# A change to a kernel

A Trainium2 kernel in Tile. Each change is traced through the code before it is run; then its result is given, and at the end why.

## The inputs

From the reference program:

~~~python
D_MODEL = 1024
BATCH = 1
SEQ = 256
DEPTH = 2
BRANCH_WIDTH = D_MODEL // 2
N_BRANCHES = 3
A_HEAD_DIM = 64
A_HEADS = BRANCH_WIDTH // A_HEAD_DIM
IDX_HEADS = 4
IDX_DIM = 64
INDEX_TOPK = 256
B_HEAD_DIM = 64
B_HEADS = BRANCH_WIDTH // B_HEAD_DIM
C_HEAD_DIM = 128
C_HEADS = BRANCH_WIDTH // C_HEAD_DIM
CONV_WIDTH = 4
DELTA_CHUNK = 64
Q_BLOCK = 128
ROPE_THETA = 500000.0
ROT_DIM = A_HEAD_DIM // 4
FFN_DIM = 2 * D_MODEL
NORM_EPS = 1e-6
L2_EPS = 1e-6
IN_SIZES = (
    A_HEADS * A_HEAD_DIM,
    A_HEAD_DIM,
    A_HEAD_DIM,
    IDX_HEADS * IDX_DIM,
    IDX_DIM,
    IDX_HEADS,
    3 * BRANCH_WIDTH,
    B_HEADS,
    3 * BRANCH_WIDTH,
    BRANCH_WIDTH,
    C_HEADS,
    C_HEADS,
    N_BRANCHES * D_MODEL,
)
IN_DIM = 7636
kernel_name = 'hybrid_dsa_fox_gdn_macaron'
_drawn_inputs = setup_inputs
def setup_inputs(seed: int = 0) -> dict:
    key = jax.random.key(seed)
    ks = jax.random.split(key, 24)
    f32 = jnp.float32
    def nrm(k, shape, scale):
        return jax.random.normal(k, shape, f32) * scale
    def gain(k, shape):
        return 1.0 + 0.02 * jax.random.normal(k, shape, f32)
    dt = jnp.exp(jax.random.uniform(ks[10], (DEPTH, C_HEADS), f32, np.log(0.001), np.log(0.1)))
    return {
        'x': nrm(ks[0], (BATCH, SEQ, D_MODEL), 1.0),
        'ffn1_norm': gain(ks[1], (DEPTH, D_MODEL)),
        'ffn1_w_in': nrm(ks[2], (DEPTH, D_MODEL, 2 * FFN_DIM), D_MODEL ** -0.5),
        'ffn1_w_out': nrm(ks[3], (DEPTH, FFN_DIM, D_MODEL), FFN_DIM ** -0.5),
        'mix_norm': gain(ks[4], (DEPTH, D_MODEL)),
        'w_in': nrm(ks[5], (DEPTH, D_MODEL, IN_DIM), D_MODEL ** -0.5),
        'b_gate': nrm(ks[6], (DEPTH, N_BRANCHES * D_MODEL), 0.1),
        'b_forget': 3.0 + nrm(ks[7], (DEPTH, B_HEADS), 0.5),
        'conv_w': nrm(ks[8], (DEPTH, CONV_WIDTH, 3 * BRANCH_WIDTH), CONV_WIDTH ** -0.5),
        'a_log': jnp.log(jax.random.uniform(ks[9], (DEPTH, C_HEADS), f32, 1.0, 16.0)),
        'dt_bias': dt + jnp.log(-jnp.expm1(-dt)),
        'delta_norm': gain(ks[11], (DEPTH, C_HEAD_DIM)),
        'w_branch_a': nrm(ks[12], (DEPTH, BRANCH_WIDTH, D_MODEL), BRANCH_WIDTH ** -0.5),
        'w_branch_b': nrm(ks[13], (DEPTH, BRANCH_WIDTH, D_MODEL), BRANCH_WIDTH ** -0.5),
        'w_branch_c': nrm(ks[14], (DEPTH, BRANCH_WIDTH, D_MODEL), BRANCH_WIDTH ** -0.5),
        'w_out': nrm(ks[15], (DEPTH, D_MODEL, D_MODEL), D_MODEL ** -0.5),
        'ffn2_norm': gain(ks[16], (DEPTH, D_MODEL)),
        'ffn2_w_in': nrm(ks[17], (DEPTH, D_MODEL, 2 * FFN_DIM), D_MODEL ** -0.5),
        'ffn2_w_out': nrm(ks[18], (DEPTH, FFN_DIM, D_MODEL), FFN_DIM ** -0.5),
        'final_norm': gain(ks[19], (D_MODEL,)),
    }
def setup_inputs(seed=0):
    import zlib
    import numpy as np
    out = dict(_drawn_inputs(seed))
    spreads = {}
    factors = {'ffn1_norm': 2.71, 'delta_norm': 5.07, 'ffn2_norm': 4.522, 'final_norm': 2.841}
    for name, (base, spread) in spreads.items():
        noise = np.random.default_rng([zlib.crc32(name.encode()), seed]).standard_normal(out[name].shape)
        drawn = base * np.exp(spread * noise) if base else spread * noise
        out[name] = jnp.asarray(drawn.astype(out[name].dtype))
    for name, factor in factors.items():
        out[name] = (out[name] * factor).astype(out[name].dtype)
    return out
~~~

## The kernel

This version passes the check below. Parts that the changes do not touch are left out, as marked.

~~~python
from contextlib import ExitStack
import numpy as np
import concourse.bass as bass
import concourse.tile as tile
from concourse import mybir
from concourse._compat import with_exitstack
F32 = mybir.dt.float32
F32R = mybir.dt.float32r
AF = mybir.ActivationFunctionType
OP = mybir.AluOpType
AX = mybir.AxisListType
P = 128
D = 1024
T = 256
KD = D // P
DEPTH = 2
FFN = 2 * D
BW = D // 2
CD = 128
EPS = 1e-6
L2_EPS = 1e-6
NEG = -1e30
GONE = -3e38
TOPK = T // 4
UK = 2
UN = 512
SCOLS = 468
S_IQ, S_IK, S_AK, S_AV, S_IW, S_BF, S_CB, S_CA = 0, 256, 320, 384, 448, 452, 460, 464
LEVELS = (16,)
C_ID, C_TRI, C_MASK, C_MASKT, C_LVL = 0, 128, 384, 640, 768
C_ROPE = C_LVL + 128 * len(LEVELS)
C_SEL = C_ROPE + 32
C_D16 = C_SEL + 10
C_O16 = C_D16 + 128
C_E16 = C_O16 + 128
N_CONST = C_E16 + 16
P_NORM, P_CONV = 0, 24
N_PAR = 72
R_DN, R_ALOG, R_DT, R_BF = 0, 128, 132, 136
N_ROW = 144
LOG1P = [1.0 / (2 * i + 1) for i in range(9)]
CP = 0.6
CADD = 1
SEQ = (("g", 0), ("g", 1), ("b", 0), ("g", 2), ("b", 1), ("b", 2))
PACE = 0.6
OFF = 1000
EOFF = 1000
GD = 3.0
LIM = 3.0
class Engine:
    def __init__(self, emit, engine, fixed, per):
        self.emit, self.engine, self.fixed, self.per, self.t = emit, engine, fixed, per, 0.0
    def __getattr__(self, name):
        f = getattr(self.engine, name)
        def call(*args, **kw):
            aps = [a for a in (*args, *kw.values()) if hasattr(a, "shape")]
            n = max(int(np.prod(a.shape[1:])) for a in aps)
# ... lines 58 to 68 left out
class Emit:
# ... lines 70 to 77 left out
        self.V = Engine(self, nc.vector, 0.07, 0.00104)
        self.S = Engine(self, nc.scalar, 0.1, 0.00083)
        self.G = Engine(self, nc.gpsimd, 0.1, 0.0022)
        self.tasks = []
        self.raw, self.parts = {}, {}
        self.dma_i = self.split_i = self.used = 0
    def issue_dma(self):
        i = self.dma_i
        if i < len(self.units):
            ap, n = self.units[i]
            r = self.raw_pool.tile([P, UK, UN], F32, name=f"raw{i}", tag="raw")
            self.nc.sync.dma_start(r[:, :, :n], ap)
            self.raw[i] = r
            self.dma_i += 1
    def split(self):
# ... lines 93 to 97 left out
        hi = self.hl_pool.tile([P, UK, UN], F32R, name=f"hi{i}", tag="hi")
        lo = self.hl_pool.tile([P, UK, UN], F32R, name=f"lo{i}", tag="lo")
        with self.tc.high_priority(offset=OFF):
            self.S.activation(hi[:, :, :n], r[:, :, :n], AF.Copy)
            self.V.tensor_tensor(lo[:, :, :n], r[:, :, :n], hi.bitcast(F32)[:, :, :n], op=OP.subtract)
        self.parts[i] = (hi, lo)
        self.split_i += 1
        self.issue_dma()
    def next_unit(self):
        while self.split_i < min(self.used + self.n_hl, len(self.units)):
            self.split()
        self.used += 1
        return self.parts.pop(self.used - 1)
    def mm(self, out, lhsT, rhs, start=True, stop=True, cost=0.218):
        self.nc.tensor.matmul(out, lhsT, rhs, start=start, stop=stop, skip_group_check=True)
        self.t += cost
    def tr(self, out, in_, ident):
        self.nc.tensor.transpose(out, in_, ident)
        self.t += 0.11
    def add(self, gen, rank=0, pace=PACE):
        task = [self.t, gen, self.t, rank, pace]
        self.tasks.append(task)
        self.tasks.sort(key=lambda a: a[3])
        return task
    def run(self, gen):
        task = self.add(gen)
        self.step(task)
        return task
    def step(self, task):
        self.fin, self.chain, self.last = self.t, self.t, None
        try:
            d = next(task[1]) or 0.0
            task[2] = max(task[2], self.fin + 0.25) + d
            task[0] = self.t + task[4] * max(task[2] - self.t, 0.0)
        except StopIteration:
            self.tasks = [a for a in self.tasks if a is not task]
    def live(self, task):
        return any(a is task for a in self.tasks)
    def tick(self):
        for task in list(self.tasks):
            if max(self.V.t, self.S.t) > self.t + self.limit:
                return
            if task[0] <= self.t and self.live(task):
                self.step(task)
    def finish(self, task):
        while self.live(task):
            self.step(task)
    def finish_all(self):
        while self.tasks:
            self.step(min(self.tasks, key=lambda a: a[0]))
@with_exitstack
def trunk_kernel(ctx: ExitStack, tc: tile.TileContext, x, consts, par, rows, bgate, fnorm,
# ... lines 150 to 153 left out
    cp = ctx.enter_context(tc.tile_pool(name="cp", bufs=1))
    rawp = ctx.enter_context(tc.tile_pool(name="rawp", bufs=4))
    hlp = ctx.enter_context(tc.tile_pool(name="hlp", bufs=3))
    wk = ctx.enter_context(tc.tile_pool(name="wk", bufs=2))
    dp = ctx.enter_context(tc.tile_pool(name="dp", bufs=2, space=bass.MemoryType.DRAM))
    ps = ctx.enter_context(tc.tile_pool(name="ps", bufs=4, space=bass.MemoryType.PSUM))
    pa = ctx.enter_context(tc.tile_pool(name="pa", bufs=2, space=bass.MemoryType.PSUM))
    pc = ctx.enter_context(tc.tile_pool(name="pc", bufs=2, space=bass.MemoryType.PSUM))
# ... lines 162 to 178 left out
    E = Emit(tc, rawp, hlp, units, 4, 3)
    V, S, G = E.V, E.S, E.G
    xs = cp.tile([P, 2, D], F32, name="xs")
    for tb in range(2):
        nc.sync.dma_start(xs[:, tb, :], x[tb])
    cst = cp.tile([P, N_CONST], F32, name="cst")
    nc.scalar.dma_start(cst, consts)
    prm = cp.tile([P, DEPTH, N_PAR], F32, name="prm")
    nc.scalar.dma_start(prm, par)
    for _ in range(4):
        E.issue_dma()
    row = cp.tile([P, DEPTH, N_ROW], F32, name="row")
    nc.scalar.dma_start(row, bass.AP(tensor=rows.tensor, offset=rows.offset,
                                     ap=[[0, P], [N_ROW, DEPTH], [1, N_ROW]]))
    ident = cst[:, C_ID:C_ID + P]
    tri1 = cst[:, C_TRI:C_TRI + 2 * P]
    ones = cst[:, C_TRI + P:C_TRI + 2 * P]
    mask = cst[:, C_MASK:C_MASK + 2 * P]
    maskT = cst[:, C_MASKT:C_MASKT + P]
    mhalf = cp.tile([P, 8], F32, name="mhalf")
    V.memset(mhalf, -0.5)
    phalf = cp.tile([P, 8], F32, name="phalf")
    V.memset(phalf, 0.5)
    has_m = any(p == "m" for p, _ in phases)
    if has_m:
        ohr = cp.tile([P, 8], F32R, name="ohr")
        V.tensor_copy(ohr, cst[:, C_SEL + 2:C_SEL + 10])
    def k4(name, dt=F32):
        return wk.tile([P, 1024], dt, name=name, tag="k4", bufs=21)
    def ktiles(name, n):
        return [v3(k4(name, F32R), 4) for _ in range(n)]
    def kt(s, k, n=1):
        return s[k // 4][:, k % 4, :] if n == 1 else s[k // 4][:, k % 4:k % 4 + n, :]
    def kt32(s, k, n=1):
        a = s[k // 4].bitcast(F32)
        return a[:, k % 4, :] if n == 1 else a[:, k % 4:k % 4 + n, :]
    def v3(t, a):
        return t.rearrange("p (a b) -> p a b", a=a)
    def sumsq(ssq, n):
        for tb in range(2):
            sq = wk.tile([P, 512], F32, name="sq", tag="k2", bufs=6)
            S.activation(sq, xs[:, tb, n * 512:(n + 1) * 512], AF.Square,
                                 accum_out=ssq[:, tb, n:n + 1])
    def rms(ssq):
        r = wk.tile([P, 2], F32, name="rstd", tag="rstd", bufs=2)
        V.tensor_tensor(r, ssq[:, :, 0], ssq[:, :, 1], op=OP.add)
        V.tensor_scalar(r, r, 1.0 / D, EPS, op0=OP.mult, op1=OP.add)
        G.tensor_tensor(out=r, in0=r, in1=mhalf[:, :2], op=OP.pow)
        return r
    def x_half(nrm, n, xh, xl, ssq):
        sumsq(ssq, n)
        yield
        for j in range(2):
            pt = (pa if j else pc).tile([P, 2, T], F32, name="xt", tag="s")
# ... lines 233 to 236 left out
            for i in range(2):
# ... lines 238 to 240 left out
                V.scalar_tensor_tensor(kt(xl, k), pt[:, i, :], gain, kt32(xh, k),
                                               op0=OP.mult, op1=OP.subtract)
    def new_xt():
        xh, xl = ktiles("xh", 2), ktiles("xl", 2)
        ssq = wk.tile([P, 2, 2], F32, name="ssq", tag="ssq", bufs=2)
        return xh, xl, ssq
    def form_a(pt, sh, sl, ks, wh, wl, n, first, last):
        for tb in range(2):
            t0 = tb * P
            for i in range(UK):
                k = ks + i
                a, b = first and i == 0, last and i == UK - 1
                E.mm(pt[tb][:, :n], kt(sh, k)[:, t0:t0 + P], wh[:, i, :n], a, False, 0.216)
                E.mm(pt[tb][:, :n], kt(sh, k)[:, t0:t0 + P], wl[:, i, :n], False, False, 0.216)
                E.mm(pt[tb][:, :n], kt(sl, k)[:, t0:t0 + P], wh[:, i, :n], False, b, 0.216)
                E.tick()
    def form_b(pt, sh, sl, ks, wh, wl, first, last):
        for m in range(4):
            o = pt[m // 2][:, (m % 2) * T:(m % 2 + 1) * T]
            m0 = m * P
            for i in range(UK):
                k = ks + i
                a, b = first and i == 0 and m % 2 == 0, last and i == UK - 1
                E.mm(o, wh[:, i, m0:m0 + P], kt(sh, k), a, False, 0.109)
                E.mm(o, wh[:, i, m0:m0 + P], kt(sl, k), False, False, 0.109)
                E.mm(o, wl[:, i, m0:m0 + P], kt(sh, k), False, b, 0.109)
            E.tick()
    def banks(name):
        return [ps.tile([P, 512], F32, name=name, tag="mm") for _ in range(2)]
    def gemm(sh, sl, form, n=UN, need=()):
        pt = banks("pt")
        for u in range(KD // UK):
            wh, wl = E.next_unit()
            for uu, task in need:
                if uu == u:
                    E.finish(task)
            if form == "a":
                form_a(pt, sh, sl, u * UK, wh, wl, n, u == 0, u == KD // UK - 1)
            else:
                form_b(pt, sh, sl, u * UK, wh, wl, u == 0, u == KD // UK - 1)
        return pt
    def ffn_act(pt, c, rs, hh, hl):
        h = []
        for tb in range(2):
            th = wk.tile([P, T], F32, name="th", tag="k1", bufs=5)
            S.activation(th, pt[tb][:, :T], AF.Tanh, scale=rs[:, 2 + tb:3 + tb])
            a = wk.tile([P, T], F32, name="ha", tag="k1", bufs=5)
            V.scalar_tensor_tensor(a, th, 1.0, pt[tb][:, :T], op0=OP.add, op1=OP.mult)
            b = wk.tile([P, T], F32, name="hb", tag="k1", bufs=5)
# ... lines 290 to 292 left out
        tp = (pa if c % 2 else pc).tile([P, 2, T], F32, name="hT", tag="s")
# ... lines 294 to 296 left out
        S.activation(kt(hh, 2 * c, 2), tp, AF.Copy)
        V.tensor_tensor(kt(hl, 2 * c, 2), tp, kt32(hh, 2 * c, 2), op=OP.subtract)
    def norm_gain(i, l):
        return prm[:, l, P_NORM + 8 * i:P_NORM + 8 * (i + 1)]
    def next_norm(pi):
        if pi + 1 < len(phases):
            p, l = phases[pi + 1]
            return norm_gain({"f1": 0, "m": 1, "f2": 2}[p], l)
        return None
    def ffn(pi, st):
# ... lines 307 to 311 left out
        for c in range(8):
            need = [(0, tasks[0]), (2, tasks[1])] if c == 0 else ()
            pt = gemm(xh, xl, "a", need=need)
            if c == 0:
                r = rms(ssq)
                rs = wk.tile([P, 6], F32, name="rs", tag="rs")
# ... lines 318 to 325 left out
                wh, wl = E.next_unit()
                E.finish(htask[u])
                form_a(pt, hh, hl, u * UK, wh, wl, UN, u == 0, u == 7)
            for tb in range(2):
                xn = xs[:, tb, n * 512:(n + 1) * 512]
                V.scalar_tensor_tensor(xn, pt[tb], 0.5, xn, op0=OP.mult, op1=OP.add)
            if nxt is not None:
                ntasks.append(E.run(x_half(nxt, n, new[0], new[1], new[2])))
            else:
                sumsq(new[2], n)
        return (*new, ntasks)
    def k2(name):
        return wk.tile([P, 512], F32, name=name, tag="k2", bufs=6)
    def tiny(name, n, bufs=2):
        return wk.tile([P, n], F32, name=name, tag="t_" + name, bufs=bufs)
    def rows_bc(r, name):
        pt = pa.tile([P, 512], F32, name="bc", tag="s")
        for tb in range(2):
            E.tr(pt[:, tb * P:(tb + 1) * P], r[:, tb:tb + 1].to_broadcast([P, P]), ident)
        o = wk.tile([P, T], F32, name=name, tag=name, bufs=1)
        S.activation(o, pt[:, :T], AF.Copy)
        return o
    def conv_evac(pt, xpad, rbc):
        for j in range(2):
            V.tensor_tensor(xpad[:, 2 * j:2 * j + 2, 3:], v3(pt[j], 2),
                                    rbc[:, None, :].to_broadcast([P, 2, T]), op=OP.mult)
    def conv(xpad, cw, blk, fm):
        f = v3(fm, 4)
        for m in range(4):
            w = lambda i: cw[:, 4 * (blk + m) + i:4 * (blk + m) + i + 1]
            S.activation(f[:, m, :], xpad[:, m, 0:T], AF.Copy, scale=w(0))
            for i in range(1, 4):
# ... lines 358 to 360 left out
        for j in range(2):
            s = slice(j * 512, (j + 1) * 512)
            th = k2("cth")
            S.activation(th, fm[:, s], AF.Tanh)
            V.scalar_tensor_tensor(fm[:, s], th, 1.0, fm[:, s], op0=OP.add, op1=OP.mult)
            yield
    def gates_small(l, sm, gd):
        rw = row[:, l]
        bc = lambda a, b: rw[:, None, a:b].to_broadcast([P, 2, b - a])
        z = tiny("z", 24)
        zv = v3(z, 2)
        V.tensor_tensor(zv[:, :, :8], sm[:, :, S_BF:S_BF + 8], bc(R_BF, R_BF + 8), op=OP.add)
        V.tensor_tensor(zv[:, :, 8:], sm[:, :, S_CA:S_CA + 4], bc(R_DT, R_DT + 4), op=OP.add)
        V.tensor_scalar(zv[:, :, :8], zv[:, :, :8], -1.0, None, op0=OP.mult)
        e = tiny("e", 24)
        V.scalar_tensor_tensor(e, z, -1.0, z, op0=OP.mult, op1=OP.max)
        S.activation(e, e, AF.Exp, scale=-1.0)
        bt = gd["beta"] = tiny("beta", 8)
        S.activation(v3(bt, 2), sm[:, :, S_CB:S_CB + 4], AF.Tanh, scale=0.5)
        ea = tiny("ea", 4)
        S.activation(ea, rw[:, R_ALOG:R_ALOG + 4], AF.Exp)
        V.tensor_scalar(bt, bt, 1.0, 0.5, op0=OP.add, op1=OP.mult)
        s = tiny("s", 24)
        V.tensor_scalar(s, e, 2.0, None, op0=OP.add)
        V.reciprocal(s, s)
        V.tensor_tensor(s, s, e, op=OP.mult)
        s2 = tiny("s2", 24)
        V.tensor_tensor(s2, s, s, op=OP.mult)
        p = tiny("p", 24)
        V.tensor_scalar(p, s2, LOG1P[-1], None, op0=OP.mult)
        for c in LOG1P[-2:0:-1]:
            V.scalar_tensor_tensor(p, p, c, s2, op0=OP.add, op1=OP.mult)
        V.scalar_tensor_tensor(p, p, 1.0, s, op0=OP.add, op1=OP.mult)
        V.tensor_scalar(z, z, 0.0, None, op0=OP.max)
        V.scalar_tensor_tensor(p, p, 2.0, z, op0=OP.mult, op1=OP.add)
        pv = v3(p, 2)
        lf = gd["lf"] = tiny("lf", 256, 1)
        V.tensor_scalar(lf.rearrange("p (t a h) -> p t a h", t=2, a=16),
                                pv[:, :, None, :8].to_broadcast([P, 2, 16, 8]), -1.0, None, op0=OP.mult)
        g = tiny("g", 8)
        V.scalar_tensor_tensor(v3(g, 2), pv[:, :, 8:], -1.0, ea[:, None, :].to_broadcast([P, 2, 4]),
                                       op0=OP.mult, op1=OP.mult)
        yield GD
        pt = pc.tile([P, 512], F32, name="gc", tag="s")
        E.mm(pt[:, 0:8], tri1[:, :P], g, True, True)
        E.mm(pt[:, 8:12], ones, g[:, 0:4], False, True)
        gc, ngc = gd["gc"], gd["ngc"] = tiny("gc", 12), tiny("ngc", 8)
        V.tensor_copy(gc, pt[:, 0:12])
        V.tensor_scalar(ngc, gc[:, :8], -1.0, None, op0=OP.mult)
        eg = gd["eg"] = tiny("eg", 12)
        S.activation(eg, gc, AF.Exp)
        kd = gd["kdec"] = tiny("kdec", 4)
        V.tensor_tensor(kd, gc[:, 8:12], gc[:, 0:4], op=OP.subtract)
        S.activation(kd, kd, AF.Exp)
    def branch_c(l, qkv, gd, hh, hl, need):
# ... lines 416 to 418 left out
        q4, kk4, vv4 = v3(fq, 4), v3(fk, 4), v3(fv, 4)
        ssk = tiny("ssk", 8)
        eT = []
        for t in range(2):
            pt = pc.tile([P, 512], F32, name="gr", tag="s")
            for h in range(4):
                E.tr(pt[:, h * P:(h + 1) * P], gd["gc"][:, 4 * t + h:4 * t + h + 1].to_broadcast([P, P]), ident)
            e = k2("eT")
            V.tensor_tensor(v3(e, 4), v3(pt, 4), maskT[:, None, :].to_broadcast([P, 4, P]), op=OP.add)
            for h in range(4):
                c = 4 * t + h
# ... lines 430 to 432 left out
            yield
        nT, wT = k4("nT"), k4("wT")
        sc = tiny("sc", 8)
        junk = tiny("junk", P)
        for t in range(2):
            for hp in range(2):
                pt = pc.tile([P, 2, 2, P], F32, name="gq", tag="s")
# ... lines 440 to 447 left out
                                                   accum_out=ssk[:, c:c + 1])
                c = 4 * t + 2 * hp
                s = sc[:, c:c + 2]
                V.tensor_scalar(ssk[:, c:c + 2], ssk[:, c:c + 2], L2_EPS, None, op0=OP.add)
                V.reciprocal(s, ssk[:, c:c + 2])
                V.tensor_tensor(s, s, gd["beta"][:, c:c + 2], op=OP.mult)
                for i in range(2):
                    ee = eT[t][:, (2 * hp + i) * P:(2 * hp + i + 1) * P]
                    for j, dst in ((0, nT), (1, wT)):
                        V.scalar_tensor_tensor(dst[:, (c + i) * P:(c + i + 1) * P], pt[:, i, j, :],
                                                       sc[:, c + i:c + i + 1], ee, op0=OP.mult, op1=OP.mult)
                yield
        rk = tiny("rk", 8)
        G.tensor_tensor(out=rk, in0=ssk, in1=phalf, op=OP.pow)
        kdf = tiny("kdf", 4)
        V.tensor_tensor(kdf, gd["kdec"], sc[:, :4], op=OP.mult)
        aq = tiny("aq", 8)
        for t in range(2):
            pt = pc.tile([P, 512], F32, name="qt", tag="s")
            for h in range(4):
                E.tr(pt[:, h * P:(h + 1) * P], q4[:, h, t * P:(t + 1) * P], ident)
            for h in range(4):
                c = 4 * t + h
                S.activation(junk, pt[:, h * P:(h + 1) * P], AF.Square, accum_out=aq[:, c:c + 1])
            yield
        V.tensor_scalar(aq, aq, L2_EPS, CD * EPS, op0=OP.add, op1=OP.mult)
        rv, kd = k4("rv"), k2("kd")
        for t in range(2):
            pt = pc.tile([P, 512], F32, name="vt", tag="s")
            for h in range(4):
                E.tr(pt[:, h * P:(h + 1) * P], vv4[:, h, t * P:(t + 1) * P], ident)
            for h in range(4):
                c = 4 * t + h
                S.activation(rv[:, c * P:(c + 1) * P], pt[:, h * P:(h + 1) * P], AF.Copy,
                                     scale=rk[:, c:c + 1])
            yield
        pt = pc.tile([P, 512], F32, name="kt", tag="s")
        for h in range(4):
            E.tr(pt[:, h * P:(h + 1) * P], kk4[:, h, 0:P], ident)
        for h in range(4):
            S.activation(kd[:, h * P:(h + 1) * P], pt[:, h * P:(h + 1) * P], AF.Copy, scale=kdf[:, h:h + 1])
        yield
        Z, X, T1 = k4("Z"), k4("X"), k4("T1")
        half = lambda a, t: a[:, t * 512:(t + 1) * 512]
        nd, nb, zc = k4("nd"), [k4("nb") for _ in range(2)], tiny("zc", P, 1)
        for t in range(2):
            V.tensor_tensor(v3(half(nd, t), 4), v3(half(nT, t), 4),
                            cst[:, None, C_O16:C_O16 + P].to_broadcast([P, 4, P]), op=OP.mult)
        cp16 = tiny("cp16", P, 1)
        V.tensor_reduce(v3(cp16, 8), nd.rearrange("p (q k r) -> p q r k", q=8, k=8), axis=AX.X, op=OP.add)
        G.tensor_copy(v3(zc, 8), cst[:, None, C_E16:C_E16 + 16].to_broadcast([P, 8, 16]))
        dr = dp.tile([P, P], F32, name="dr", tag="dr")
        nc.sync.dma_start(dr, cp16)
        for i in range(2):
            nc.sync.dma_start(nb[i], bass.AP(tensor=dr.tensor, offset=dr.offset + i * 1024,
                                               ap=[[2048, 8], [0, 16], [1, 1024]]))
        yield 4.0
        zv = v3(zc, 8)
        tmp = tiny("ztmp", P, 1)
        for m in range(15):
            k = 15 - m
            G.tensor_tensor(out=v3(tmp, 8)[:, :, :k], in0=nb[m // 8].rearrange("p (m q r) -> p m q r", m=8, q=8)[:, m % 8, :, m + 1:],
                            in1=zv[:, :, m:m + 1].to_broadcast([P, 8, k]), op=OP.mult)
            G.tensor_tensor(out=zv[:, :, m + 1:], in0=zv[:, :, m + 1:], in1=v3(tmp, 8)[:, :, :k], op=OP.subtract)
            if m % 4 == 3:
                yield
        for t in range(2):
            V.tensor_tensor(half(Z, t).rearrange("p (q k r) -> p q k r", q=4, k=8),
                            zv[:, 4 * t:4 * t + 4, None, :].to_broadcast([P, 4, 8, 16]),
                            cst[:, None, C_D16:C_D16 + P].rearrange("p o (k r) -> p o k r", k=8).to_broadcast([P, 4, 8, 16]),
                            op=OP.mult)
            V.transpose(half(X, t), half(Z, t))
        for t in range(2):
            pt = pc.tile([P, 512], F32, name="t1", tag="s")
            for h in range(4):
                c = 4 * t + h
                E.mm(pt[:, h * P:(h + 1) * P], nT[:, c * P:(c + 1) * P], X[:, c * P:(c + 1) * P])
            V.tensor_tensor(v3(half(T1, t), 4), v3(pt, 4),
                            cst[:, None, C_LVL:C_LVL + P].to_broadcast([P, 4, P]), op=OP.mult)
            yield
        for t in range(2):
            pt = pc.tile([P, 512], F32, name="dz", tag="s")
            for h in range(4):
                c = 4 * t + h
                E.mm(pt[:, h * P:(h + 1) * P], T1[:, c * P:(c + 1) * P], Z[:, c * P:(c + 1) * P])
            V.tensor_tensor(half(Z, t), half(Z, t), pt, op=OP.subtract)
            V.transpose(half(X, t), half(Z, t))
            yield
        nv, xv, zv8, tv = v3(nT, 8), v3(X, 8), v3(Z, 8), v3(T1, 8)
        for b in (32, 64):
            tops = range(0, P, 2 * b)
            for src in range(2):
                for r0 in tops:
                    top, bot = slice(r0, r0 + b), slice(r0 + b, r0 + 2 * b)
                    pt = pc.tile([P, 512], F32, name="lv", tag="s")
# ... lines 543 to 553 left out
            if b == 32:
                pt = pc.tile([P, 512], F32, name="xz", tag="s")
# ... lines 556 to 559 left out
                yield
        vh, o = T1, X
        St = k2("St")
        def solve(t):
            pt = pc.tile([P, 512], F32, name="vh", tag="s")
            for h in range(4):
                c = 4 * t + h
                E.mm(pt[:, h * P:(h + 1) * P], Z[:, c * P:(c + 1) * P], rv[:, c * P:(c + 1) * P])
            S.activation(half(vh, t), pt, AF.Copy)
        def wv(t):
            pt = pc.tile([P, 512], F32, name="wv", tag="s")
            for h in range(4):
                c = 4 * t + h
                E.mm(pt[:, h * P:(h + 1) * P], wT[:, c * P:(c + 1) * P], vh[:, c * P:(c + 1) * P])
            return pt
        solve(0)
        yield
        pt = pc.tile([P, 512], F32, name="st", tag="s")
# ... lines 578 to 580 left out
        pt = wv(0)
        V.tensor_copy(half(o, 0), pt)
        yield
        pt = pc.tile([P, 512], F32, name="ks", tag="s")
        for h in range(4):
            E.mm(pt[:, h * P:(h + 1) * P], kk4[:, h, P:T], St[:, h * P:(h + 1) * P])
        eks = k2("eks")
        for h in range(4):
            S.activation(eks[:, h * P:(h + 1) * P], pt[:, h * P:(h + 1) * P], AF.Copy,
                                 scale=gd["eg"][:, 4 + h:5 + h])
        V.tensor_tensor(half(rv, 1), half(rv, 1), eks, op=OP.subtract)
        pt = pc.tile([P, 512], F32, name="qs", tag="s")
        for h in range(4):
# ... lines 594 to 600 left out
        pt = wv(1)
        V.tensor_tensor(half(o, 1), half(o, 1), pt, op=OP.add)
        so = tiny("so", 8)
        for c in range(8):
            S.activation(junk, o[:, c * P:(c + 1) * P], AF.Square, accum_out=so[:, c:c + 1])
        V.scalar_tensor_tensor(so, so, 1.0 / CD, aq, op0=OP.mult, op1=OP.add)
        G.tensor_tensor(out=so, in0=so, in1=mhalf, op=OP.pow)
# ... lines 608 to 612 left out
        for j in range(2):
            pt = pc.tile([P, 2, T], F32, name="yc", tag="s")
# ... lines 615 to 620 left out
            S.activation(kt(hh, 8 + 2 * j, 2), pt, AF.Copy)
            V.tensor_tensor(kt(hl, 8 + 2 * j, 2), pt, kt32(hh, 8 + 2 * j, 2), op=OP.subtract)
    def rope(t, n0, nh):
        for tb in range(2):
            v = t[:, tb, n0:n0 + 64 * nh].rearrange("p (h d) -> p h d", d=64)
            x1, x2 = v[:, :, 0:8], v[:, :, 8:16]
            c = cst[:, None, C_ROPE + 8 * tb:C_ROPE + 8 * tb + 8].to_broadcast([P, nh, 8])
            s = cst[:, None, C_ROPE + 16 + 8 * tb:C_ROPE + 24 + 8 * tb].to_broadcast([P, nh, 8])
            r = [tiny(f"rp{i}", 64).rearrange("p (h d) -> p h d", d=8)[:, :nh, :] for i in range(4)]
            for o, a, b in ((r[0], x1, c), (r[1], x2, s), (r[2], x2, c), (r[3], x1, s)):
                G.tensor_tensor(out=o, in0=a, in1=b, op=OP.mult)
            G.tensor_tensor(out=x1, in0=r[0], in1=r[1], op=OP.subtract)
            G.tensor_tensor(out=x2, in0=r[2], in1=r[3], op=OP.add)
    def softmax_pv(br, bias, score, pv, hh, hl):
# ... lines 635 to 637 left out
        def logits(j):
            b, p0, npair = jobs[j]
            n = P * (b + 1)
            L = k4("L")
            lv = L.rearrange("p (h s) -> p h s", s=n)
            nh = 2 * npair
            mx, rs = tiny("mx", 8, 3), tiny("rsum", 8, 3)
            pts = [pa.tile([P, npair, n], F32, name="lg", tag="s") for _ in range(2)]
            for i in range(npair):
                for g in range(2):
                    score(pts[g][:, i, :], rows[g], p0 + i, g, b, i == 0)
            for g in range(2):
                V.tensor_tensor(lv[:, g * npair:(g + 1) * npair, :], pts[g],
                                bias(b)[:, None, :].to_broadcast([P, npair, n]), op=OP.add)
            V.tensor_reduce(mx[:, :nh], lv, axis=AX.X, op=OP.max, negate=True)
            for h in range(nh):
# ... lines 654 to 659 left out
        def transposes(j):
            b, p0, npair = jobs[j]
            lv = pr.pop(j)
            ptt[j] = []
            for kb in range(b + 1):
                for h0 in range(0, 2 * npair, 4):
                    pt = pa.tile([P, 512], F32, name="pT", tag="s")
                    for h in range(4):
                        E.tr(pt[:, h * P:(h + 1) * P], lv[:, h0 + h, kb * P:(kb + 1) * P], ident)
                    o = k2("PT")
                    S.activation(o, pt, AF.Copy)
                    ptt[j].append(o)
        def values(j):
            b, p0, npair = jobs[j]
            pts = ptt.pop(j)
            pt = pa.tile([P, npair, P], F32, name="pv", tag="s")
# ... lines 676 to 697 left out
    def branch_a(sm, aq, hh, hl):
# ... lines 699 to 709 left out
        for tb in range(2):
            pt = pa.tile([P, 4, P], F32, name="ti", tag="s")
# ... lines 712 to 719 left out
        for b in range(2):
            n = P * (b + 1)
            r = k4("rel")
            for g in range(2):
                pt = pa.tile([P, 2, T], F32, name="ix", tag="s")
# ... lines 725 to 728 left out
            sc = wk.tile([P, T], F32, name="score", tag="k1", bufs=5)
# ... lines 730 to 743 left out
            bb = wk.tile([P, T], F32, name="selb", tag=f"selb{b}", bufs=1)
# ... lines 745 to 747 left out
            if b == 0:
                for tb in range(2):
                    pt = pa.tile([P, 4, P], F32, name="tq", tag="s")
# ... lines 751 to 753 left out
        def score(o, rr, p, g, b, first):
            E.mm(o, qv[rr, p, b * P:(b + 1) * P], iv[rr, 3, :P * (b + 1)], first, True, cost=0.217 * (b + 1))
        def pv(pt, rows, pe, po, p0, npair, kb, first, last):
            for rr, m in zip(rows, (pe, po)):
                E.mm(pt[rr].rearrange("p a b -> p (a b)"), sm[:, kb, S_AV:S_AV + 64], m, first, last,
                     cost=0.12 * npair)
        yield from softmax_pv(0, lambda b: bias[b][:, :P * (b + 1)], score, pv, hh, hl)
    def branch_b(gd, bq, bk, bv, hh, hl, after):
        E.finish(after)
        pt = pa.tile([P, 512], F32, name="cc", tag="s")
# ... lines 764 to 766 left out
        cr = wk.tile([P, T], F32R, name="cr", tag="cr", bufs=1)
        cq = wk.tile([P, T], F32R, name="cq", tag="cq", bufs=1)
        ct = wk.tile([P, T], F32, name="ct", tag="ct", bufs=1)
        V.tensor_copy(cq, pt[:, 0:T])
        V.tensor_scalar(ct, cq.bitcast(F32), cst[:, C_SEL:C_SEL + 1], None, op0=OP.mult)
        V.scalar_tensor_tensor(cr, pt[:, 0:T], cst[:, C_SEL + 1:C_SEL + 2], ct,
                                       op0=OP.mult, op1=OP.subtract)
        yield
        qv, kv, vv = v3(bq, 4), v3(bk, 4), v3(bv, 2)
        def score(o, rr, p, g, b, first):
            n = P * (b + 1)
            h = 2 * p + g
            E.mm(o, qv[rr, p, b * P:(b + 1) * P], kv[rr, p, :n], first, False, cost=0.217 * (b + 1))
            E.mm(o, ohr[rr, h:h + 1].to_broadcast([64, P]), cr[rr, :n], False, True, cost=0.109)
        def pv(pt, rows, pe, po, p0, npair, kb, first, last):
            for i in range(npair):
                for g, m in enumerate((pe, po)):
                    h = 2 * (p0 + i) + g
                    E.mm(pt[rows[g], i, :], vv[:, kb, 64 * h:64 * h + 64], m[:, i * P:(i + 1) * P],
                         first and i == 0, last, cost=0.135)
        yield from softmax_pv(1, lambda b: mask[:, P * (1 - b):], score, pv, hh, hl)
    def mixer(pi, st):
        xh, xl, ssq, tasks = st
# ... lines 790 to 792 left out
        cw = wk.tile([P, 48], F32, name="cw", tag="cw", bufs=1)
        S.mul(cw, prm[:, l, P_CONV:P_CONV + 48], 0.5)
        xpads = wk.tile([P, 2, 4, T + 3], F32, name="xpads", tag="mrg", bufs=1)
# ... lines 796 to 798 left out
        for c in range(3):
            pt = gemm(xh, xl, "b", need=[(0, tasks[0]), (2, tasks[1])] if c == 0 else ())
            if c == 0:
                r = rms(ssq)
                r8 = tiny("r8", 2)
                V.tensor_scalar(r8, r, 0.125, None, op0=OP.mult)
                rbc = rows_bc(r, "rbc")
                rbc8 = wk.tile([P, T], F32, name="rbc8", tag="rbc8", bufs=1)
                G.tensor_scalar(rbc8, rbc, 0.125, None, op0=OP.mult)
            xpad = xpads[:, c % 2]
            with tc.high_priority(offset=EOFF):
                conv_evac(pt, xpad, rbc)
                fm = k4("fm" + "qkv"[c])
            need.append(E.run(conv(xpad, cw, 4 * c, fm)))
            qkv.append(fm)
        pt = gemm(xh, xl, "a", n=SCOLS)
        sm = wk.tile([P, 2, SCOLS], F32, name="sm", tag="sm", bufs=1)
        with tc.high_priority(offset=EOFF):
            for tb in range(2):
                S.activation(sm[:, tb, :], pt[tb][:, :SCOLS], AF.Copy, scale=r[:, tb:tb + 1])
        need.append(E.run(gates_small(l, sm, gd)))
        if CADD == 0:
            tcc = E.add(branch_c(l, qkv, gd, hh, hl, need), -1, CP)
        pt = gemm(xh, xl, "a")
        aq = k4("aq")
        with tc.high_priority(offset=EOFF):
            for tb in range(2):
                S.activation(v3(aq, 2)[:, tb, :], pt[tb], AF.Copy, scale=r8[:, tb:tb + 1])
        if CADD == 1:
            tcc = E.add(branch_c(l, qkv, gd, hh, hl, need), -1, CP)
        ta = E.run(branch_a(sm, v3(aq, 2), hh, hl))
        if CADD == 2:
            tcc = E.add(branch_c(l, qkv, gd, hh, hl, need), -1, CP)
        pt = gemm(xh, xl, "a")
        zs = gd["zs"] = k4("zs")
        with tc.high_priority(offset=EOFF):
            for tb in range(2):
                z = zs[:, tb * 512:(tb + 1) * 512]
                S.activation(z, pt[tb], AF.Copy, scale=r[:, tb:tb + 1])
                th = k2("zth")
                S.activation(th, z, AF.Tanh, scale=0.5)
                V.scalar_tensor_tensor(z, th, 1.0, z, op0=OP.add, op1=OP.mult)
                dn = row[:, l, None, R_DN:R_DN + P].to_broadcast([P, 4, P])
                V.scalar_tensor_tensor(v3(z, 4), v3(z, 4), 0.5, dn, op0=OP.mult, op1=OP.mult)
        if CADD == 3:
            tcc = E.add(branch_c(l, qkv, gd, hh, hl, need), -1, CP)
        bqk = []
        for i in range(2):
            pt = gemm(xh, xl, "b")
            o = k4("bqk")
            with tc.high_priority(offset=EOFF):
                for j in range(2):
                    V.tensor_tensor(v3(o[:, j * 512:(j + 1) * 512], 2), v3(pt[j], 2),
                                            (rbc8, rbc)[i][:, None, :].to_broadcast([P, 2, T]), op=OP.mult)
            bqk.append(o)
        pt = gemm(xh, xl, "a")
        bv = k4("bv")
        with tc.high_priority(offset=EOFF):
            for tb in range(2):
                S.activation(v3(bv, 2)[:, tb, :], pt[tb], AF.Copy, scale=r[:, tb:tb + 1])
        tbb = E.add(branch_b(gd, bqk[0], bqk[1], bv, hh, hl, ta))
        m = wk.tile([P, 2, D], F32, name="mrg", tag="mrg", bufs=1)
        mt = []
        mh, ml = [None] * 2, [None] * 2
        def m_half(n):
            yield
            mh[n], ml[n] = ktiles("mh", 1)[0], ktiles("ml", 1)[0]
            for j in range(2):
                pt = (pa if j else pc).tile([P, 2, T], F32, name="mt", tag="s")
                for i in range(2):
                    k = 4 * n + 2 * j + i
                    for tb in range(2):
                        E.tr(pt[:, i, tb * P:(tb + 1) * P], m[:, tb, k * P:(k + 1) * P], ident)
                k = 4 * n + 2 * j
                S.activation(kt(mh, k, 2), pt, AF.Copy, scale=0.5)
                V.scalar_tensor_tensor(kt(ml, k, 2), pt, 0.5, kt32(mh, k, 2), op0=OP.mult, op1=OP.subtract)
        gates = [[], [], []]
        def gate(br):
            for n in range(2):
                bg = k2("bg")
                nc.sync.dma_start(bg, bass.AP(tensor=bgate.tensor,
                                                offset=bgate.offset + l * 3 * D + br * D + n * 512,
                                                ap=[[0, P], [1, 512]]))
                pt = gemm(xh, xl, "a")
                tt = wk.tile([P, 2, 512], F32, name="gate", tag="gate", bufs=4)
                with tc.high_priority(offset=EOFF):
                    for tb in range(2):
                        V.scalar_tensor_tensor(tt[:, tb, :], pt[tb], r[:, tb:tb + 1], bg, op0=OP.mult, op1=OP.add)
                        S.activation(tt[:, tb, :], tt[:, tb, :], AF.Tanh, scale=0.5)
                gates[br].append(tt)
        def branch(br):
            ts = gates[br]
            E.finish((ta, tbb, tcc)[br])
            for n in range(2):
                pt = banks("pbr")
                for u in range(2):
                    wh, wl = E.next_unit()
                    form_a(pt, hh, hl, 4 * br + UK * u, wh, wl, UN, u == 0, u == 1)
                with tc.high_priority(offset=EOFF):
                    for tb in range(2):
                        mm = m[:, tb, n * 512:(n + 1) * 512]
                        if br == 0:
                            V.scalar_tensor_tensor(mm, ts[n][:, tb, :], 1.0, pt[tb], op0=OP.add, op1=OP.mult)
                        else:
                            tmp = k2("mtmp")
                            V.scalar_tensor_tensor(tmp, ts[n][:, tb, :], 1.0, pt[tb], op0=OP.add, op1=OP.mult)
                            V.tensor_tensor(mm, mm, tmp, op=OP.add)
                if br == 2:
                    mt.append(E.run(m_half(n)))
        for kind, br in SEQ:
            (gate if kind == "g" else branch)(br)
        new = new_xt()
        po = [banks("pmo") for _ in range(2)]
# ... lines 912 to 921 left out
                    if n == 0:
                        ntasks = [E.run(x_half(nxt, 0, *new)) if nxt is not None else sumsq(new[2], 0)]
        ntasks.append(E.run(x_half(nxt, 1, *new)) if nxt is not None else sumsq(new[2], 1))
        return (*new, ntasks)
    first = new_xt()
    g0 = norm_gain({"f1": 0, "m": 1, "f2": 2}[phases[0][0]], phases[0][1])
    st = (*first, [E.run(x_half(g0, n, *first)) for n in range(2)])
    for pi, (p, l) in enumerate(phases):
        st = ffn(pi, st) if p != "m" else mixer(pi, st)
    E.finish_all()
    r = rms(st[2])
    for n in range(2):
        gf = wk.tile([P, 512], F32, name="gf", tag="k2", bufs=6)
        nc.sync.dma_start(gf, bass.AP(tensor=fnorm.tensor, offset=fnorm.offset + n * 512, ap=[[0, P], [1, 512]]))
        for tb in range(2):
            o = wk.tile([P, 512], F32, name="of", tag="k2", bufs=6)
            V.scalar_tensor_tensor(o, xs[:, tb, n * 512:(n + 1) * 512], r[:, tb:tb + 1], gf,
                                           op0=OP.mult, op1=OP.mult)
            (nc.sync if tb else nc.scalar).dma_start(out[tb, :, n * 512:(n + 1) * 512], o)
def pack(w, n=UN):
    lead = w.shape[:-2]
    k, c = w.shape[-2:]
    w = w.reshape(*lead, k // (UK * P), UK, P, c // n, n)
    a = len(lead)
    return np.ascontiguousarray(w.transpose(*range(a), a + 3, a, a + 2, a + 1, a + 4))
def pack_ffn_in(w):
    l, k, c = w.shape
    w = w.reshape(l, k, 2, 8, c // 16).transpose(0, 1, 3, 2, 4).reshape(l, k, c)
    return pack(w)
def shape_consts():
# ... lines 952 to 962 left out
    c[:, C_D16:C_D16 + P] = i[:, None] // 16 == i[None, :] // 16
    c[:, C_O16:C_O16 + P] = c[:, C_D16:C_D16 + P] - np.eye(P)
    c[:, C_E16:C_E16 + 16] = i[:, None] % 16 == i[None, :16]
    pos = np.arange(T, dtype=np.float32)
    inv = np.power(np.float32(500000.0), -np.arange(0, 16, 2, dtype=np.float32) / np.float32(16))
# ... lines 968 to 978 left out
def layout(inp):
# ... lines 980 to 983 left out
    par[:, :, P_CONV:] = a["conv_w"].reshape(DEPTH, 4, 12, P).transpose(3, 0, 2, 1).reshape(P, DEPTH, 48)
    rows = np.concatenate([a["delta_norm"], a["a_log"], a["dt_bias"], a["b_forget"]], axis=1)
    w = a["w_in"]
    o = np.cumsum([0, 512, 64, 64, 256, 64, 4, 1536, 8, 1536, 512, 4, 4, 3072])
    col = lambda i: w[:, :, o[i]:o[i + 1]]
    wms = pack(np.concatenate([col(3), col(4), col(1), col(2), col(5), col(7), col(10), col(11)], axis=2), SCOLS)[:, 0]
    wmx = pack(np.concatenate([col(8), col(0), col(6), col(9), col(12)], axis=2))
    wbr = np.stack([pack(a["w_branch_" + n]) for n in "abc"], axis=1)
    return {
        "x": a["x"].reshape(2, P, D), "consts": shape_consts(), "par": par, "rows": rows,
# ... lines 994 to 998 left out
def kernel(**inputs):
# ... lines 1000 to 1003 left out
    for name, v in layout(inputs).items():
        v = np.ascontiguousarray(v)
        arrays[f"in_{name}"] = v
        args[name] = nc.dram_tensor(f"in_{name}", v.shape, mybir.dt.from_np(v.dtype), kind="ExternalInput").ap()
    out = nc.dram_tensor("out_0", (2, P, D), F32, kind="ExternalOutput").ap()
# ... lines 1009 to 1013 left out
~~~

## The check

Each version is built for the chip and then run in the instruction-level simulator with its race detector on. The run must end, and the outputs must be finite and agree with the reference within bounds. A version can fail by a data race, a semaphore race, a deadlock, NaN or inf, wrong values, a read of memory that it has not written, or a refusal by the build. The simulator fills memory that was never written with NaN and refuses most reads of bytes that still belong to an earlier tile. Tile gives a tile its slot at its first write; tiles of one tag take their slots in the order in which the code first writes them, while other ready work may be reordered; a deadlock over slots is found when the kernel is built. The race detector takes semaphore waits and drains, with what follows from them, as order. Queue order serves between TensorE's matmuls and transposes, except in the row-tile case below; on another engine it does not order a compute instruction's write after an earlier compute instruction's read, whatever the distance. It also counts as data races, when nothing orders them, two engines on one PSUM bank and 32-partition quadrant, reads included; two matmuls from different row tiles of one tiling mode into one bank and quadrant; and two Pool instructions in which different Q7 cores both read or both write the same 16 partitions, the cores being counted from each operand's start partition. A wait on an engine's compute instruction covers its earlier compute instructions. Most reads of SBUF or PSUM bytes last written under another tensor's name are refused, padding included.

## Change 1, to the kernel above

~~~diff
--- before.py
+++ after.py
@@ -39,8 +39,11 @@
 R_DN, R_ALOG, R_DT, R_BF = 0, 128, 132, 136
 N_ROW = 144
 LOG1P = [1.0 / (2 * i + 1) for i in range(9)]
-CP = 0.6
-CADD = 1
+CP = 0.3
+K2 = 6
+K4 = 21
+GB = 2
+CADD = 3
 SEQ = (("g", 0), ("g", 1), ("b", 0), ("g", 2), ("b", 1), ("b", 2))
 PACE = 0.6
 OFF = 1000
@@ -204,7 +207,7 @@
         ohr = cp.tile([P, 8], F32R, name="ohr")
         V.tensor_copy(ohr, cst[:, C_SEL + 2:C_SEL + 10])
     def k4(name, dt=F32):
-        return wk.tile([P, 1024], dt, name=name, tag="k4", bufs=21)
+        return wk.tile([P, 1024], dt, name=name, tag="k4", bufs=K4)
     def ktiles(name, n):
         return [v3(k4(name, F32R), 4) for _ in range(n)]
     def kt(s, k, n=1):
@@ -216,7 +219,7 @@
         return t.rearrange("p (a b) -> p a b", a=a)
     def sumsq(ssq, n):
         for tb in range(2):
-            sq = wk.tile([P, 512], F32, name="sq", tag="k2", bufs=6)
+            sq = wk.tile([P, 512], F32, name="sq", tag="k2", bufs=K2)
             S.activation(sq, xs[:, tb, n * 512:(n + 1) * 512], AF.Square,
                                  accum_out=ssq[:, tb, n:n + 1])
     def rms(ssq):
@@ -335,7 +338,7 @@
                 sumsq(new[2], n)
         return (*new, ntasks)
     def k2(name):
-        return wk.tile([P, 512], F32, name=name, tag="k2", bufs=6)
+        return wk.tile([P, 512], F32, name=name, tag="k2", bufs=K2)
     def tiny(name, n, bufs=2):
         return wk.tile([P, n], F32, name=name, tag="t_" + name, bufs=bufs)
     def rows_bc(r, name):
@@ -457,6 +460,20 @@
                         V.scalar_tensor_tensor(dst[:, (c + i) * P:(c + i + 1) * P], pt[:, i, j, :],
                                                        sc[:, c + i:c + i + 1], ee, op0=OP.mult, op1=OP.mult)
                 yield
+        half = lambda a, t: a[:, t * 512:(t + 1) * 512]
+        nd, nb, zc = k4("nd"), [k4("nb") for _ in range(2)], tiny("zc", P, 1)
+        for t in range(2):
+            V.tensor_tensor(v3(half(nd, t), 4), v3(half(nT, t), 4),
+                            cst[:, None, C_O16:C_O16 + P].to_broadcast([P, 4, P]), op=OP.mult)
+        cp16 = tiny("cp16", P, 1)
+        V.tensor_reduce(v3(cp16, 8), nd.rearrange("p (q k r) -> p q r k", q=8, k=8), axis=AX.X, op=OP.add)
+        G.tensor_copy(v3(zc, 8), cst[:, None, C_E16:C_E16 + 16].to_broadcast([P, 8, 16]))
+        dr = dp.tile([P, P], F32, name="dr", tag="dr")
+        nc.sync.dma_start(dr, cp16)
+        for i in range(2):
+            nc.sync.dma_start(nb[i], bass.AP(tensor=dr.tensor, offset=dr.offset + i * 1024,
+                                               ap=[[2048, 8], [0, 16], [1, 1024]]))
+        yield
         rk = tiny("rk", 8)
         G.tensor_tensor(out=rk, in0=ssk, in1=phalf, op=OP.pow)
         kdf = tiny("kdf", 4)
@@ -487,21 +504,6 @@
         for h in range(4):
             S.activation(kd[:, h * P:(h + 1) * P], pt[:, h * P:(h + 1) * P], AF.Copy, scale=kdf[:, h:h + 1])
         yield
-        Z, X, T1 = k4("Z"), k4("X"), k4("T1")
-        half = lambda a, t: a[:, t * 512:(t + 1) * 512]
-        nd, nb, zc = k4("nd"), [k4("nb") for _ in range(2)], tiny("zc", P, 1)
-        for t in range(2):
-            V.tensor_tensor(v3(half(nd, t), 4), v3(half(nT, t), 4),
-                            cst[:, None, C_O16:C_O16 + P].to_broadcast([P, 4, P]), op=OP.mult)
-        cp16 = tiny("cp16", P, 1)
-        V.tensor_reduce(v3(cp16, 8), nd.rearrange("p (q k r) -> p q r k", q=8, k=8), axis=AX.X, op=OP.add)
-        G.tensor_copy(v3(zc, 8), cst[:, None, C_E16:C_E16 + 16].to_broadcast([P, 8, 16]))
-        dr = dp.tile([P, P], F32, name="dr", tag="dr")
-        nc.sync.dma_start(dr, cp16)
-        for i in range(2):
-            nc.sync.dma_start(nb[i], bass.AP(tensor=dr.tensor, offset=dr.offset + i * 1024,
-                                               ap=[[2048, 8], [0, 16], [1, 1024]]))
-        yield 4.0
         zv = v3(zc, 8)
         tmp = tiny("ztmp", P, 1)
         for m in range(15):
@@ -511,6 +513,7 @@
             G.tensor_tensor(out=zv[:, :, m + 1:], in0=zv[:, :, m + 1:], in1=v3(tmp, 8)[:, :, :k], op=OP.subtract)
             if m % 4 == 3:
                 yield
+        Z, X, T1 = k4("Z"), k4("X"), k4("T1")
         for t in range(2):
             V.tensor_tensor(half(Z, t).rearrange("p (q k r) -> p q k r", q=4, k=8),
                             zv[:, 4 * t:4 * t + 4, None, :].to_broadcast([P, 4, 8, 16]),
@@ -875,12 +878,12 @@
         gates = [[], [], []]
         def gate(br):
             for n in range(2):
-                bg = k2("bg")
+                bg = wk.tile([P, 512], F32, name="bg", tag="bg", bufs=2)
                 nc.sync.dma_start(bg, bass.AP(tensor=bgate.tensor,
                                                 offset=bgate.offset + l * 3 * D + br * D + n * 512,
                                                 ap=[[0, P], [1, 512]]))
                 pt = gemm(xh, xl, "a")
-                tt = wk.tile([P, 2, 512], F32, name="gate", tag="gate", bufs=4)
+                tt = wk.tile([P, 2, 512], F32, name="gate", tag="gate", bufs=GB)
                 with tc.high_priority(offset=EOFF):
                     for tb in range(2):
                         V.scalar_tensor_tensor(tt[:, tb, :], pt[tb], r[:, tb:tb + 1], bg, op0=OP.mult, op1=OP.add)
@@ -931,10 +934,10 @@
     E.finish_all()
     r = rms(st[2])
     for n in range(2):
-        gf = wk.tile([P, 512], F32, name="gf", tag="k2", bufs=6)
+        gf = wk.tile([P, 512], F32, name="gf", tag="k2", bufs=K2)
         nc.sync.dma_start(gf, bass.AP(tensor=fnorm.tensor, offset=fnorm.offset + n * 512, ap=[[0, P], [1, 512]]))
         for tb in range(2):
-            o = wk.tile([P, 512], F32, name="of", tag="k2", bufs=6)
+            o = wk.tile([P, 512], F32, name="of", tag="k2", bufs=K2)
             V.scalar_tensor_tensor(o, xs[:, tb, n * 512:(n + 1) * 512], r[:, tb:tb + 1], gf,
                                            op0=OP.mult, op1=OP.mult)
             (nc.sync if tb else nc.scalar).dma_start(out[tb, :, n * 512:(n + 1) * 512], o)
~~~

### Trace

**Step 1, the diff in order.**
- Constants: `CP` 0.6 → 0.3, `CADD` 1 → 3; new `K2 = 6`, `K4 = 21`, `GB = 2`. `SEQ` is unchanged.
- `k4`, `sumsq`, `k2`, `gf`, `of`: literals become `K4` and `K2`, with equal values.
- `branch_c`: `half`, `nd`, `nb`, `zc`, `cp16`, the `dr` store and both reloads move ahead of `rk`; `yield 4.0` becomes `yield`. Tags k4, t_zc, t_cp16, dr.
- `Z, X, T1 = k4(...)` moves below the 15-trip Pool loop.
- `gate`: `bg` leaves tag k2 for a tag `bg`, bufs=2, [128, 512] F32. Tag `gate` goes from bufs=4 to `GB` = 2, [128, 2, 512] F32.

**Step 2, space.** Tag `bg` adds 2 × 2048 = 4096 bytes per partition. Tag `gate` drops from 4 × 4096 to 2 × 4096, which is 8192 fewer. `k2` and `k4` keep 6 and 21 slots. The net is 4096 bytes less, so the pools still fit.

**Step 3, moved block: are its inputs written first?** `nd` reads `nT` and `cst`. Both halves of `nT` are written by the `dst` loop over t = 0, 1 and hp = 0, 1, which ends just above the new place. `cp16` reads the whole of `nd`, with both halves written. `zc` comes from `cst`. Every name is defined before use: `half` is now defined earlier and is still visible to the later code. Nothing here reads unwritten bytes.

**Step 4, the DRAM round trip.** `dr` is a [128, 128] tile, written whole from `cp16`. Reload i starts at offset i · 1024 with dims [2048, 8], [0, 16], [1, 1024]. For i = 1 the last element is 1024 + 7 · 2048 + 1023 = 16383, the last of 16384. The destination has 8 · 16 = 128 partitions by 1024. Two DMAs on one queue are not ordered by the queue, as the Trainium skill's DMA page states (*Two DMAs through the same engine are not ordered*), so a semaphore wait must stand between store and load. `dr` comes from the pool `dp`, and the load's pattern is built over `dr.tensor`, so Tile tracks the dependence and emits the wait. The lines are moved verbatim. Replacing `yield 4.0` alters only emission pacing: the Pool loop reading `nb` depends on the tile, not on that delay.

**Step 5, `Z`, `X`, `T1` later.** Their first uses are `V.tensor_tensor(half(Z, t)...)`, `V.transpose(half(X, t), half(Z, t))` and `V.tensor_tensor(v3(half(T1, t), 4), ...)`, all below the new line. Slots are assigned at first write in either version, so that move alone changes nothing about slots.

The order of k4 first writes does change: `nd` and `nb` now precede `rv`. With `CADD = 3`, `branch_c` also enters the task list after the `zs` gemm. The full k4 life span cannot be summed, because branch_a, softmax_pv and the mixer are partly left out. This place stays open, without a finding.

**Step 6, `tcc` under CADD = 3.** The line `if CADD == 3: tcc = E.add(...)` runs before `branch` reads `(ta, tbb, tcc)[br]`. `gd["zs"]` is set earlier still. The name exists when used.

**Step 7, `bg`.** Each `gate` call makes two `bg` tiles. A tile's readers are the two `scalar_tensor_tensor` lines of its own trip n, so the third `bg` write (g1, n = 0) waits for g0, n = 0 to finish reading. Its release does not depend on any branch. By itself it is sound.

**Step 8, tag `gate` with two slots: who holds them?** `SEQ` runs g0, g1, b0, g2, b1, b2. Each g writes two tiles:
- g0, n = 0 → G0, slot 0; g0, n = 1 → G1, slot 1.
- g1, n = 0 → G2, which needs slot 0 back; g1, n = 1 → G3, which needs slot 1 back.

The last readers of G0 and G1 are in `branch(0)`: `V.scalar_tensor_tensor(mm, ts[n][:, tb, :], 1.0, pt[tb], ...)`. That call is emitted after g1. With four slots G2 and G3 had slots of their own. With two, the write of G2 waits for branch 0, n = 0.

**Step 9, can branch 0 run ahead of g1's evacuation?** The scheduler may reorder ready work, so a late write of G2 is not yet a deadlock. The question is whether b0 needs something that g1 holds. It reads `pt = banks("pbr")`, two tiles of tag `mm` in `ps`, which has 4 slots. The gemms take from the same tag:
- g1, n = 0: `pt`, two tiles, M0 and M1.
- g1, n = 1: `pt`, two tiles, M2 and M3.
- b0, n = 0: `pbr`, two tiles, M4 and M5.

Tiles of one tag are first written in code order, so M4 and M5 come after M0 to M3. Before M4 can be written, one of those four must be free, since all four slots are counted by M0 to M3. M0 and M1 are released by their readers, `V.scalar_tensor_tensor(tt[:, tb, :], pt[tb], ...)` with `tt` = G2. M2 and M3 are released by the same line with `tt` = G3.

**Step 10, the cycle.**
- Write of G2 waits for the release of G0.
- Release of G0 waits for b0, n = 0, which reads M4 and M5.
- Write of M4 waits for a free slot of tag `mm`, hence for an evacuation of M0/M1 into G2 or of M2/M3 into G3.
- G3 waits for G1, read in b0, n = 1, whose `pbr` pair comes later than M4 and M5.

Every edge returns to G2. Could `tc.high_priority(offset=EOFF)` open it? It raises the priority of the evacuation, but supplies no slot. Could another task help? The tasks `ta`, `tbb` and `tcc` read neither `gates` nor these `mm` tiles in the printed lines, and pools `pa` and `pc` are separate. The cycle holds whatever their order.

**Step 11, the weight tiles as a second hold.** The hi/lo tiles have three slots and are consumed by the matmuls of M0 to M3, which themselves can run. They are not needed for the cycle.

**Step 12, later trips.** g2 is emitted after b0 but before b1 has read G2 and G3. The same shape would recur: G4 needs G2, b1's `pbr` needs the banks of g2's two gemms. The first mixer stops at g1 already.

**Step 13, weighing.** The moved DRAM round trip reads only written data, and space shrinks. The k4 order is unsettled, but trouble there would also be over slots. The gate/`mm` cycle is closed by printed lines alone: `bufs=GB`, `SEQ`, `ps` with `bufs=4`, and two banks per gemm. It exists on every schedule, and a deadlock over slots is found when the kernel is built. The forecast is a deadlock at the build, with g1's gate tile waiting for branch 0 and branch 0 waiting for a PSUM bank held by g1.

Verdict before the run: it deadlocks (chance of passing: 3 in 100).

### Result

The version deadlocked.

~~~text
DeadlockException: Deadlock detected!
Tile bg_3580 (needed by I-3581, InstDMACopy from kernel.py::882) is waiting for a slot of tag 'bg' (without tag= or offset=, a tile's tag is its name) of pool 'wk' (bufs=2); all of that tag's slots are held by bg_3338, bg_3419.
Tile gate_3414 (needed by I-3415, InstTensorScalarPtr from kernel.py::70) is waiting for a slot of tag 'gate' (without tag= or offset=, a tile's tag is its name) of pool 'wk' (bufs=2); all of that tag's slots are held by gate_3216, gate_3333.
Tile pbr_3500 (needed by I-3508, InstMatmult from kernel.py::115) is waiting for a slot of tag 'mm' of pool 'ps' (bufs=4); all of that tag's slots are held by pt_3340, pt_3341, pt_3421, pt_3422.
Tile hi103_3520 (needed by I-3522, InstActivation from kernel.py::70) is waiting for a slot of tag 'hi' of pool 'hlp' (bufs=3); all of that tag's slots are held by hi100_3459, hi101_3477, hi102_3502.
Tile raw107_3524 (needed by I-3525, InstDMACopy from kernel.py::92) is waiting for a slot of tag 'raw' of pool 'rawp' (bufs=4); all of that tag's slots are held by raw103_3445, raw104_3463, raw105_3481, raw106_3506.
If the tiles on a line above must be live at the same time, raise bufs= for their tag or give some of them another tag.
  line 1012, in kernel: with tile.TileContext(nc, schedule_with_timeline_sim=True) as tc:
~~~

## Trying a fix

Steps 8 to 10 found this fault. gate_3414 is G2, behind G0 and G1 (gate_3216, gate_3333). pbr_3500 is branch 0's bank, behind pt_3340, pt_3341, pt_3421 and pt_3422. A third slot lets G2 evacuate one pair; `GB = 2` is the fault.

~~~diff
--- before.py
+++ after.py
@@ -43,5 +43,5 @@
 K2 = 6
 K4 = 21
-GB = 2
+GB = 3
 CADD = 3
 SEQ = (("g", 0), ("g", 1), ("b", 0), ("g", 2), ("b", 1), ("b", 2))
~~~

G2 takes the third slot and frees two banks. Branch 0, n = 0 then runs and releases G0 for G3. G4, G5 and branch 1 repeat this. Gate gives back 4096 bytes per partition and bg takes 4096, so space equals the original. The message lists no k2 or k4 tile, but later k4 order under the moved branch_c, or a mixer not yet reached, may still hide a second deadlock. Chance of passing: 84 in 100.

The patched version passed the check.

The run confirms that a third slot breaks the cycle and that the moved round trip, `CADD = 3`, `CP = 0.3` and tag `bg` pass with it; it was not run on a chip. The patch cures the fault but gives up the two-slot gate and the 4096 bytes saved. In the repeat at g2, G4 takes G1's slot, freed by branch 0, n = 1, and G5 takes G2's slot, freed by branch 1, n = 0.

## Why change 1 failed

The deciding rule is that tiles of one tag are first written in code order, so no reordering or priority can give a later tile of tag `mm` a bank past those that g1 fills. It comes from the slot order stated in the check. Before the change the literal `bufs=4` on tag `gate` protected these lines: both g1 trips could evacuate before branch 0 had read anything.

On a chip. The build stops while the instructions are being ordered, so no program exists and nothing reaches a chip.

The trace in hindsight. The forecast was right, and for the right cause; steps 8 to 10 decided it. The space sum holds for the failing version: net 4096 bytes less.

Step 7 followed only the third `bg` write. The fifth, bg_3580, does hang, because its slot holders are read by the blocked g1 evacuations. Step 11 left out that the three held hi tiles are branch 0's own: 48 units for ffn, 36 for the mixer before the gates and 16 for g0 and g1 put its first at unit 100. They are blocked by the cycle without causing it.

Step 5 left the k4 order open, partly on left-out lines. The patched version keeps `CP = 0.3`, `CADD = 3`, `K4 = 21` and the order inside `branch_c`, and it passes, so that order brings no deadlock there. Step 12's repeat at g2 with two slots is not run; with three slots g2 passes.

To carry over. When a change lowers `bufs` of a tag, count the tiles of that tag that the code first writes before the earliest one's last reader. If they are more than `bufs`, check whether that reader needs a slot, of any tag, that only the blocked writes would free.
